# A change to a kernel

A Trainium2 kernel in raw Bass. Each change is traced through the code before it is run; then its result is given, and at the end why.

## The inputs

From the reference program:

~~~python
D_MODEL = 1024
BATCH = 1
SEQ = 256
DEPTH = 1
RW_HEAD_DIM = 64
RW_WIDTH = D_MODEL // 2
RW_HEADS = RW_WIDTH // RW_HEAD_DIM
RW_DECAY_RANK = 64
RW_ICLR_RANK = 64
RW_GATE_RANK = 128
RW_GN_EPS = 64e-5
RET_QK_DIM = 64
RET_QK_WIDTH = D_MODEL // 2
RET_HEADS = RET_QK_WIDTH // RET_QK_DIM
RET_V_DIM = 2 * RET_QK_DIM
RET_V_WIDTH = RET_HEADS * RET_V_DIM
RET_CHUNK = 128
ROPE_BASE = 10000.0
RET_GN_EPS = 1e-5
D_FF = 2816
CONV_WIDTH = 3
RMS_EPS = 1e-6
RW_SIZES = (RW_WIDTH, RW_WIDTH, RW_WIDTH, RW_DECAY_RANK, RW_ICLR_RANK, RW_GATE_RANK)
RET_SIZES = (RET_QK_WIDTH, RET_QK_WIDTH, RET_V_WIDTH, RET_V_WIDTH)
RW_COLS = sum(RW_SIZES)
RET_COLS = sum(RET_SIZES)
IN_SIZES = (RW_COLS, RET_COLS, D_MODEL, D_MODEL)
IN_COLS = sum(IN_SIZES)
DEPTH_2 = 2
N_A_LAYERS = DEPTH_2 // 2
N_B_LAYERS = DEPTH_2 - N_A_LAYERS
SSM_EXPAND = 2
D_INNER = SSM_EXPAND * D_MODEL
SSM_HEAD_DIM = 64
SSM_HEADS = D_INNER // SSM_HEAD_DIM
SSM_GROUPS = 4
SSM_HPG = SSM_HEADS // SSM_GROUPS
def setup_inputs(seed=0):
    out = dict(first_inputs(seed))
    for name, value in second_inputs(seed + 1).items():
        if name != "x":
            out[name + "_2"] = value
    return out
def setup_inputs(seed=0):
    import zlib
    import numpy as np
    out = dict(_drawn_inputs(seed))
    spreads = {}
    factors = {'rw_w2': 8.0,
     'rw_lnx_b': 8.0,
     'ffn_conv_b': 6.115,
     'ssm_conv_b_2': 3.968,
     'kv_norm_w_2': 8.0,
     'k_norm_w_2': 8.0,
     'attn_norm_w_2': 8.0,
     'q_norm_w_2': 8.0,
     'attn_sinks_2': 34.393,
     'ple_norm_w_2': 8.0}
    for name, (base, spread) in spreads.items():
        noise = np.random.default_rng([zlib.crc32(name.encode()), seed]).standard_normal(out[name].shape)
        drawn = base * np.exp(spread * noise) if base else spread * noise
        out[name] = jnp.asarray(drawn.astype(out[name].dtype))
    for name, factor in factors.items():
        out[name] = (out[name] * factor).astype(out[name].dtype)
    return out
~~~

## The kernel

This version passes the check below. Parts that the changes do not touch are left out, as marked.

~~~python
from contextlib import ExitStack
import numpy as np
import concourse.bass as bass
from concourse import mybir
F32 = mybir.dt.float32
F32R = mybir.dt.float32r
I32 = mybir.dt.int32
ALU = mybir.AluOpType
ACT = mybir.ActivationFunctionType
AX = mybir.AxisListType
P = 128
D = 1024
KT = D // P
T = 256
# ... lines 15 to 32 left out
    before = np.where(col > row, 0.0, NEG)
# ... lines 34 to 46 left out
def weight_units():
    out = []
    def turned(name, w, c0, cols):
        for j in range(cols // 256):
            out.append((f"{name}{j}", w, 0, KT, c0 + 256 * j, 256))
# ... lines 52 to 54 left out
    def deep(name, w, n):
        for t in range(0, n, 2):
            out.append((f"{name}{t // 2}", w, t * P, 2, 0, D))
    for j in RW:
        out.append((f"rw{j}", "w_in", 0, KT, 256 * j, 256))
    for n, name in enumerate(["q", "k", "v0", "v1", "g0", "g1", "s0", "s1", "s2", "s3"]):
        rows("r" + name, "w_in", 1792 + 512 * n)
    deep("brw", "w_branch_rw", 4)
    deep("bret", "w_branch_ret", 8)
    deep("wo", "w_out", 8)
    for j in range(11):
        for part, c0 in (("g", 0), ("v", 2816)):
            out.append((f"up{j}{part}", "ffn_w_up", 0, KT, c0 + 256 * j, 256))
    deep("dn", "ffn_w_down", 22)
    turned("xbc", "ssm_in_w_2", 2048, 3072)
    out.append(("dt", "ssm_in_w_2", 0, KT, 5120, 32))
# ... lines 71 to 73 left out
    def embed(m):
        out.append((f"pp{m}", f"ple_proj_w_2:{m}", 0, 2, 0, D))
# ... lines 76 to 92 left out
QUARTERS.update({"R": 2, ("scores", 0): 4, ("scores", 1): 4, "o": 6, "yT": 6, "end": 8})
# ... lines 94 to 114 left out
def build(nc, io, out, where, ncols):
    ctx = ExitStack()
    with ctx:
# ... lines 118 to 120 left out
        def sem(name):
            if name not in sems:
                sems[name] = ctx.enter_context(nc.semaphore(name))
            return sems[name]
# ... lines 125 to 131 left out
        postw = sb("postw", [P, D])
        rowp = sb("rowp", [P, 64 + 64 + 16 + 32 * 3])
        h = sb("h", [P, 2, D])
        xT = (sb("xT_upper", [P, KT, T], F32R), sb("xT_lower", [P, KT, T], F32R))
# ... lines 136 to 138 left out
        arena = sb("arena", [P, ARENA])
# ... lines 140 to 145 left out
        def ar(at, *shape, of=arena):
            n = int(np.prod(shape))
            v = of[:, at:at + n]
            if len(shape) == 2:
                v = v.rearrange("p (a b) -> p a b", a=shape[0])
            if len(shape) == 3:
                v = v.rearrange("p (a b c) -> p a b c", a=shape[0], b=shape[1])
            if len(shape) == 4:
                v = v.rearrange("p (a b c d) -> p a b c d", a=shape[0], b=shape[1], c=shape[2])
            return v
# ... lines 156 to 163 left out
        def two(at, at2, *shape):
            return ar(at, *shape, of=split_arena), ar(at2, *shape, of=split_arena)
        hs = ar(0, 2, D)
# ... lines 167 to 173 left out
        vrow, yrow = ar(17424, 2, 512), ar(5648, 2, 512)
# ... lines 175 to 178 left out
        ex, ex2, ex3 = ar(18960, 4, 256), ar(19984, 4, 256), ar(21008, 4, 256)
        lor = ar(22032, 2, 256)
        inv, invT, t1, lk = ar(23056, 8, P), ar(24080, 8, P), ar(25104, 8, P), ar(11280, 8, P)
        mid = ar(25616, 8)
        yrw = ar(16400, 4, T)
        yrwT = two(15376, 12304, 4, T)
        vr, gr = h, ar(2048, 2, D)
        sg = ar(21520, 2, 2, D)
        qT, kTr = ar(6672, 4, T), ar(7696, 4, T)
# ... lines 188 to 197 stand in the diff
        xbc = ar(6144, 24, T)
        cbm = ar(6144, 2, 512)
        xs = ar(12288, 2, 2048)
        cacc = ar(16384, 4, T)
        xd = ar(16384, 2, 2048)
        xdd = ar(20480, 2048)
        wT = ar(22528, 2, 8, P)
        eT2 = ar(24576, 2, 512)
# ... lines 206 to 208 left out
        ygT = two(16384, 20480, 16, T)
        prow, pT = ar(2048, 2, T), two(2560, 3072, 2, T)
        psg = ar(3584, 2, 512)
        xT2 = two(20480, 22528, KT, T)
        kvr = ar(4096, 2, 512)
        aq, ag = ar(5120, 2, D), ar(7168, 2, D)
        at1, at2 = ar(9216, 2, D), ar(11264, 2, D)
        aqr = ar(13312, 2, D)
        aqT = ar(15360, 2, 4, T)
        akT = ar(17408, 2, T)
        akr = ar(17920, 2, T)
        asb = ar(18432, 2, 512)
        aeT = ar(20480, 2, 512)
        ao = ar(21504, 2, D)
        aoT = two(9216, 11264, KT, T)
        ssq, rstd = sm(0, 4), sm(4, 4)
        mean, var, rs8 = sm(8, 2, 32), sm(72, 2, 32), sm(136, 2, 32)
# ... lines 226 to 273 left out
        def tiles(ap, n):
# ... lines 275 to 295 left out
        def emptied(eng, *keys):
            for key in keys:
                bank, n = use_of[key]
                eng.wait_ge(psum_emptied[bank], n)
# ... lines 300 to 307 left out
        def _(pe):
            mm = pe.matmul
            def turns(key, bank, ins):
                ps = take(pe, key, bank)
                for j, a in enumerate(ins):
                    m, n = a.shape
                    last = pe.transpose(ps[0:n, j * P:j * P + m], a, ident[0:m, 0:m])
                fill(last, key)
            def norm_turns(n):
                for i in range(2):
                    pe.wait_ge(sem("rows_scaled"), 2 * n + i + 1)
                    for q in range(2):
                        turns(("nT", n, i, q), (0 if n in (3, 5) else 4) + 2 * i + q, [hs[:, i, P * (4 * q + j):P * (4 * q + j + 1)]
# ... lines 321 to 325 left out
            def unit(name):
                n = index[name]
                pe.wait_ge(lowers, n + 1)
                return tiles(part(upper, PARTS, n), n), tiles(part(lower, LOADS, n), n)
# ... lines 330 to 338 left out
            every = slice(None)
            def turned(name, keys, banks, norm=None):
                w = unit(name)
                for c in range(2):
                    ps = take(pe, keys[c], banks[c])
                    for k in range(KT):
                        if norm is not None and c == 0 and k % 4 == 0:
                            xT_ready(norm, 2 + k // 2)
                        last = mm3(ps[:, 0:T], both(w, every, k, slice(c * P, c * P + P)), both(xT, every, k, every),
                                   k == 0, k == KT - 1)
                    fill(last, keys[c])
                used(name, key=keys[1])
            def deep_product(name, n, xt, key, banks, before={}):
                ps = {(i, f): take(pe, (key, i, f), banks + 2 * i + f) for i in range(2) for f in range(2)}
                for t in range(n):
                    if t in before:
                        before[t]()
                    if t % 2 == 0:
                        w = unit(f"{name}{t // 2}")
                    for i in range(2):
                        for f in range(2):
                            last = mm3(ps[i, f][:, :], both(xt, every, t, slice(i * P, i * P + P)),
                                       both(w, every, t % 2, slice(512 * f, 512 * f + 512)), t == 0, t == n - 1)
                            if t == n - 1:
                                fill(last, (key, i, f))
                    if t == n - 1:
                        used(f"{name}{t // 2}", key=(key, 1, 1))
                    elif t % 2:
                        used(f"{name}{t // 2}", last)
# ... lines 368 to 392 left out
            def dense(place):
                for m in range(*quarters[place]):
                    name, (half, r) = DENSE[m // 8], divmod(m % 8, 4)
                    i, kk = divmod(r, 2)
                    key = lambda t: (name, t)
                    if half == kk == 0:
                        dense_banks[i] = take(pe, key(i), 6 + i)
                    w = unit(f"{name}.{half}")
                    for k in (2 * kk, 2 * kk + 1):
                        last = mm3(dense_banks[i][:, :], both(xT, every, 4 * half + k, slice(i * P, i * P + P)),
                                   both(w, every, k, every), half + k == 0, half == 1 and k == 3)
                    if half and kk:
                        fill(last, key(i))
                    if i and kk:
                        used(f"{name}.{half}", *((last,) if half == 0 else (None, key(1))))
# ... lines 408 to 410 left out
            for m, j in enumerate(RW):
# ... lines 412 to 437 left out
                if m == 5:
                    pe.wait_ge(sem("knorm_wide"), 1)
                    for q in range(2):
                        ps = take(pe, ("kn", q), 4 + q)
                        for e in range(2):
                            p = 2 * q + e
                            for i in range(2):
                                last = mm(ps[:, T * e + P * i:T * e + P * i + P],
# ... lines 446 to 449 left out
            for q in range(2):
                ps = take(pe, ("bs", q), 4 + q)
                for e in range(2):
                    last = mm(ps[:, T * e:T * e + T], const("blk"), ex2[:, 2 * q + e, :], start=True, stop=True)
# ... lines 454 to 456 left out
            for i in range(2):
                turns(("vT", i), 2 + i, [pr[:, 8 + p, 1 + P * i:1 + P * i + P] for p in range(4)])
            dense("decayed")
            pe.wait_ge(sem("decayed"), 1)
            for n in range(2):
                if n == 0:
                    turns(("kbT", 0), 2, [kt[:, p, 0, :] for p in range(4)])
                    turns(("kbT", 1), 3, [bt[:, p, 0, :] for p in range(4)])
                for hd in range(8):
                    p, o = hd // 2, hd % 2
                    r = slice(64 * o, 64 * o + 64)
# ... lines 468 to 470 left out
                for o in range(2):
                    r = slice(64 * o, 64 * o + 64)
# ... lines 473 to 500 left out
                if n:
                    pe.wait_ge(sem("qk_rope"), 2)
                    for i in range(2):
                        turns(("qT", i), 2 * i, [qr[:, i, P * p:P * p + P] for p in range(4)])
                    for i in range(2):
                        turns(("kTr", i), 2 * i + 1, [kr[:, i, P * p:P * p + P] for p in range(4)])
# ... lines 507 to 528 left out
                for p in range(4):
                    if n:
                        mm(ps[:, P * p:P * p + P], zr[:, p, n, P:2 * P], s0[:, p, :], start=True, stop=False)
                    for o in range(2):
                        hd = 2 * p + o
                        c = slice(64 * hd, 64 * hd + 64)
# ... lines 535 to 537 left out
                if n == 0:
                    emptied(pe, ("kbT", 0), ("kbT", 1))
                    ps = take(pe, ("st",), 5)
                    for p in range(4):
                        c = slice(P * p, P * p + P)
# ... lines 543 to 546 left out
            def scores_of(n):
                for o in range(2):
                    r = slice(64 * o, 64 * o + 64)
# ... lines 550 to 574 left out
                    last = mm(ps[:, 256 * e:256 * e + 256], kr[:, 0, P * p:P * p + P], vr[:, 0, 256 * p:256 * p + 256],
                              start=True, stop=True)
                fill(last, ("R", g))
            dense("R")
            emptied(pe, ("qT", 0), ("qT", 1), ("kTr", 0), ("kTr", 1))
            scores_of(0)
            dense(("scores", 0))
            outputs_of(0)
            scores_of(1)
# ... lines 584 to 602 stand in the diff
            for i in range(2):
                for q in range(2):
                    turns(("mT", i, q), 4 + 2 * i + q, [mrow[:, i, P * (4 * q + j):P * (4 * q + j) + P] for j in range(4)])
            emptied(pe, *[("mT", i, q) for i in range(2) for q in range(2)])
            deep_product("wo", 8, mT, "wo", 0)
            norm_turns(1)
            for j in range(11):
                for v, name in enumerate("gv"):
                    b = 4 * (j % 2) + 2 * v
# ... lines 612 to 614 left out
            deep_product("dn", 22, actT, "dn", 0)
# ... lines 616 to 621 left out
            for i in range(2):
                for k in range(KT):
                    last = mm3(ps[:, 32 * i:32 * i + 32], both(xT, every, k, slice(i * P, i * P + P)),
                               both(w, every, k, every), k == 0, k == KT - 1)
# ... lines 626 to 635 left out
            for i in range(2):
                for q in range(4):
                    turns(("xsT", i, q), 6 + q % 2, [xbc[:, 4 * q + j, P * i:P * i + P] for j in range(4)])
            turns(("bR",), 6, [xbc[:, 16 + g, 0:P] for g in range(4)])
# ... lines 640 to 683 left out
            for i in range(2):
                for q in range(4):
                    turns(("gT", i, q), 6 + q % 2, [xs[:, i, P * (4 * q + j):P * (4 * q + j) + P] for j in range(4)])
            pe.wait_ge(sem("ygT_ready"), 8)
            def embedding_turns(m):
                pe.wait_ge(sem("p_landed"), 16 * (m + 1))
                turns(("pT", m), 7, [prow[:, i, P * k:P * k + P] for k in range(2) for i in range(2)])
            deep_product("so", 16, ygT, "so", 0, {13: lambda: embedding_turns(0)})
            def embed(m):
# ... lines 693 to 695 left out
                for f in range(2):
                    for i in range(2):
                        ps = take(pe, ("pp", m, f, i), 4 + 2 * f + i)
                        for k in range(2):
                            last = mm3(ps[:, :], both(pT, every, k, slice(i * P, i * P + P)),
                                       both(w, every, k, slice(512 * f, 512 * f + 512)), k == 0, k == 1)
# ... lines 702 to 718 left out
            def query_turns(u):
                pe.wait_ge(sem("aq_rows"), u + 1)
                for i in range(2):
                    turns(("aqT", i, u), 4 + i, [aqr[:, i, 512 * u + P * g:512 * u + P * g + P] for g in range(4)])
            def out_turns(i, q, units, bank):
                pe.wait_ge(sem("ao_rows"), units)
                turns(("aoT", i, q), bank, [ao[:, i, P * (4 * q + j):P * (4 * q + j) + P] for j in range(4)])
            ain_half(2, 0)
            pe.wait_ge(sem("ak_rows"), 1)
            turns(("akT",), 6, [akr[:, i, P * u:P * u + P] for u in range(2) for i in range(2)])
# ... lines 729 to 732 left out
            def scores(z):
                n, u, o, gh = UNITS[z]
                r = slice(64 * o, 64 * o + 64)
# ... lines 736 to 741 left out
            def unread(count, b):
                pe.wait_ge(psum_emptied[b], uses[b])
                for _ in range(count):
                    mm(PS[b][:, :], xT[0][:, 0, 0:P], xT[0][:, 0:2, :].rearrange("p a b -> p (a b)"), start=True, stop=True)
            def values(z):
# ... lines 747 to 750 left out
                turns(("eT", z), 4 + z % 2, [asb[:, z % 2, P * j:P * j + P] for j in range(4)])
# ... lines 752 to 850 left out
        def _(act):
            chain = [0]
            def link(ins):
                chain[0] += 1
                ins.then_inc(sem("act_chain"), 1)
                act.wait_ge(sem("act_chain"), chain[0])
# ... lines 857 to 868 left out
                    .then_inc(sem("operand_uppers"), 1)
# ... lines 870 to 879 left out
            def norm(n):
                for i in range(2):
# ... lines 882 to 888 left out
                    A(rstd[:, i:i + 1], ssq[:, i:i + 1], ACT.Sqrt, scale=1.0 / D, bias=eps6).then_inc(sem("root"), 1)
            def post_norm(key, count):
# ... lines 891 to 895 left out
                act.wait_ge(sem("post_sum"), count)
                A(rstd[:, 0:2], ssq[:, 0:2], ACT.Sqrt, scale=1.0 / D, bias=eps6).then_inc(sem("root2"), 1)
# ... lines 898 to 901 left out
            A(rstd[:, 3:4], eps6, ACT.Sqrt)
# ... lines 903 to 907 left out
            def dense(place):
                before, after = quarters[place]
                until = max(before, after - 3)
                for m in range(dense_at[0] + 1, until + 1):
                    name, r = DENSE[(m - 1) // 8], (m - 1) % 8 + 1
                    if r in (6, 8):
                        dense_out(name, 0 if r == 6 else 1)
                    if r in (4, 8):
                        split_to(f"{name}.{r // 4 - 1}", 2)
                dense_at[0] = max(dense_at[0], until)
            def dense_out(name, i):
# ... lines 919 to 923 left out
                elif name[1] == "g":
                    f = int(name[2])
                    copy(gr[:, i, 512 * f:512 * f + 512], (name, i), func=ACT.Silu)
# ... lines 927 to 930 left out
            for m, j in enumerate(RW):
                for c in (2 * j, 2 * j + 1):
                    ps = full(act, ("rw", c))
                    A(pr[:, c, 1:257], ps[:, 0:T], ACT.Identity, scale=keep[:, c:c + 1]).then_inc(sem("rw_kept"), 1)
# ... lines 935 to 939 left out
                if m == 2:
# ... lines 941 to 943 left out
                    for p in range(4):
                        ps = full(act, ("w", p))
                        empty(A(ld[:, p, :], ps[:, 0:T], ACT.Sigmoid, bias=pc("rw_w0", p)), ("w", p))
                        ps = full(act, ("a", p))
                        empty(A(av[:, p, :], ps[:, 0:T], ACT.Sigmoid, bias=pc("rw_a0", p)), ("a", p))
                if m == 3:
                    act.wait_ge(sem("knorm_in"), 1)
                    A(kroot[:, :, :], knorm[:, :, :], ACT.Sqrt).then_inc(sem("knorm_root"), 1)
                    for p in range(4):
                        copy(gT[:, p, :], ("g", p), T)
# ... lines 954 to 957 left out
                if m == 4:
                    act.wait_ge(sem("knorm_ready"), 1)
                    A(kwide.rearrange("p i (a b) -> p i a b", a=8), kroot.unsqueeze(3).broadcast_to([P, 2, 8, 64]), ACT.Copy) \
# ... lines 961 to 980 left out
            for n in range(2):
# ... lines 982 to 999 left out
                copy(sa[:], ("sa", n))
                dense(("sa", n))
                copy(yrow[:, n, :], ("y", n))
                dense(("y", n))
            dense("R")
            dense(("scores", 0))
            for n in range(2):
                for g in range(2):
# ... lines 1008 to 1028 stand in the diff
            split_to("bret3", 2)
            for i in range(2):
                for q in range(2):
                    upper_of(mT, ("mT", i, q), 4 * q, i)
            split_to("wo3", 1)
            post_norm("wo", 1)
            split_to("wo3", 2)
            norm(1)
            norm_upper(1)
# ... lines 1038 to 1041 left out
            for j in range(11):
                for c in range(4):
# ... lines 1044 to 1051 left out
                    A(acc[:, j % 2, c, :], ps[:, 0:T], ACT.Identity, bias=fcb(ch), scale=fcw(2, ch)) \
# ... lines 1053 to 1065 left out
            for c in range(24):
# ... lines 1067 to 1071 left out
                A(cacc[:, c % 4, :], ps[:, 0:T], ACT.Identity, bias=scb(c), scale=scw(3, c)).then_inc(sem("stap0"), 1)
# ... lines 1073 to 1108 left out
            for i in range(2):
                for g in range(4):
                    act.wait_ge(sem("yz_ready"), i + 1)
                    A(xd[:, i, 512 * g:512 * g + 512], xs[:, i, 512 * g:512 * g + 512], ACT.Square,
                      accum_out=mean[:, i, g:g + 1]).then_inc(sem("yg_sq"), 1)
            act.wait_ge(sem("yg_sq"), 8)
            A(var[:, :, 0:4], mean[:, :, 0:4], ACT.Sqrt, scale=1.0 / 512, bias=eps6).then_inc(sem("yg_root"), 1)
# ... lines 1116 to 1122 left out
                A(pT[0][:, :, :], ps[:, :].rearrange("p (a b) -> p a b", a=2), ACT.Copy).then_inc(sem("operand_uppers"), 1)
# ... lines 1124 to 1142 left out
            def head_rows(dst, sq, key, cols_):
                ps = full(act, key)
                A(sq, ps[:, 0:cols_], ACT.Square).then_inc(sem("hn_sq"), 1)
                empty(A(dst, ps[:, :], ACT.Copy), key)
            def head_root(count, m):
                act.wait_ge(sem("hn_in"), count)
                A(rs8[:, :, 0:m], var[:, :, 0:m], ACT.Sqrt).then_inc(sem("hn_root"), 1)
# ... lines 1150 to 1204 left out
        def _(ve):
            chain = [0]
            def link(ins):
                chain[0] += 1
                ins.then_inc(sem("ve_chain"), 1)
                ve.wait_ge(sem("ve_chain"), chain[0])
            TT, TS, STT = ve.tensor_tensor, ve.tensor_scalar, ve.scalar_tensor_tensor
            mul, add, sub, mx_ = ALU.mult, ALU.add, ALU.subtract, ALU.max
            def bc(a, *shape):
                return a.broadcast_to(list(shape))
# ... lines 1215 to 1226 left out
                ve.wait_ge(sem("operand_uppers"), lowered[0])
# ... lines 1228 to 1231 left out
            ve.nop().then_inc(sem("eps_set"), 1)
# ... lines 1233 to 1237 left out
            def norm(n, name, r0=0):
                for i in range(2):
                    ve.wait_ge(sem("root"), 2 * n + i + 1)
                    link(ve.reciprocal(rstd[:, i:i + 1], rstd[:, i:i + 1]))
                    TS(hs[:, i, :], h[:, i, :], rstd[:, i:i + 1], None, mul).then_inc(sem("rows_scaled"), 1)
# ... lines 1243 to 1270 left out
            def post_norm(key, n):
# ... lines 1272 to 1279 left out
                for i in range(2):
# ... lines 1281 to 1286 left out
                    TT(h[:, i, :], h[:, i, :], tmph[:, i, :], add).then_inc(sem("h_ready"), 1)
# ... lines 1288 to 1292 left out
            ve.nop().then_inc(sem("keep_ready"), 1)
# ... lines 1294 to 1296 left out
            def dense(place):
                before, after = quarters[place]
                until = max(before, after - 3)
                for m in range(dense_at[0] + 1, until + 1):
                    name, r = DENSE[(m - 1) // 8], (m - 1) % 8 + 1
                    if r in (4, 8):
                        split_to(f"{name}.{r // 4 - 1}", 2)
                dense_at[0] = max(dense_at[0], until)
            def angles():
# ... lines 1306 to 1319 left out
                link(TS(cosd[:, :, 32:64], angn[:, :, :], float(np.pi), -two_pi, ALU.is_gt, mul))
                link(TT(angn[:, :, :], angn[:, :, :], cosd[:, :, 32:64], add))
                TS(angn[:, :, :], angn[:, :, :], 3.1415925, -3.1415925, ALU.min, mx_).then_inc(sem("angles"), 1)
            def angle_rows():
                ve.wait_ge(sem("trig"), 2)
                link(ve.tensor_copy(cosd[:, :, 32:64], cosd[:, :, 0:32]))
                link(TS(sind[:, :, 0:32], sind[:, :, 32:64], -1.0, None, mul))
            for m, j in enumerate(RW):
                for c in ((13, 12) if m == 0 else (2 * j, 2 * j + 1)):
                    ps = full(ve, ("rw", c))
                    ve.wait_ge(sem("rw_kept"), 2 * m + 2)
                    ins = STT(out=pr[:, c, 2:257], in0=ps[:, 0:T - 1], scalar=pc("rw_mu", c), in1=pr[:, c, 2:257],
                              op0=mul, op1=add)
                    ins.then_inc(sem("shifted"), 1)
                for c in (2 * j, 2 * j + 1):
                    ve.wait_ge(sem("shifted"), 2 * m + 2)
                    empty(ve.nop(), ("rw", c))
# ... lines 1337 to 1342 left out
                if m == 3:
                    ps = full(ve, ("ss",))
                    empty(TS(knorm[:, :, :], ps[:, 0:16].rearrange("p (a b) -> p a b", a=2), 1e-24, None, mx_), ("ss",))
                    emptied(ve, ("ss",))
                    ve.nop().then_inc(sem("knorm_in"), 1)
                    emptied(ve, ("w", 0), ("w", 1), ("w", 2), ("w", 3))
                    for p in range(4):
                        for n in range(2):
                            c = slice(P * n, P * n + P)
                            ins = ve.tensor_tensor_scan(cc[:, p, c], bc(const("ones")[:, 0:1], P, P), ld[:, p, c], 0.0,
                                                        mul, add)
                            ins.then_inc(sem("scan"), 1)
                    ve.wait_ge(sem("knorm_root"), 1)
                    ve.reciprocal(kroot[:, :, :], kroot[:, :, :]).then_inc(sem("knorm_ready"), 1)
# ... lines 1357 to 1360 left out
                    link(TT(c4, c4, bc(mid.unsqueeze(2), P, 8, P), sub))
                    link(TT(ld[:, :, :], cc[:, :, :], ld[:, :, :], sub))
                    ve.nop().then_inc(sem("cum_ready"), 1)
                    TT(fcol[:, :], fcol[:, :], cc[:, :, 127], add).then_inc(sem("fcol_in"), 1)
                if m == 5:
                    for p in range(4):
                        ps = full(ve, ("kn", p // 2))
                        e = T * (p % 2)
                        ins = STT(out=kn[:, p, :], in0=k_[:, p, :], scalar=pc("rw_k_k", p), in1=ps[:, e:e + T],
# ... lines 1370 to 1391 left out
            for p in range(4):
                ps = full(ve, ("bs", p // 2))
                e = T * (p % 2)
                ins = TT(v_[:, p, :], v_[:, p, :], ps[:, e:e + T], mul)
# ... lines 1396 to 1401 left out
            def rope_tile(x, n, tab, t1_, t2_, dst):
                c = bc(cosd[:, tab, :].unsqueeze(1), P, n, 64)
                s1 = bc(sind[:, tab, 0:32].unsqueeze(1), P, n, 32)
                s2 = bc(sind[:, tab, 32:64].unsqueeze(1), P, n, 32)
# ... lines 1406 to 1408 left out
                link(TT(dst, t1_, t2_, add))
            def rope_piece(z):
# ... lines 1411 to 1416 left out
                ins = TT(v, v, bc(const(g).unsqueeze(2), P, 8, 64), mul)
# ... lines 1418 to 1422 left out
            for n in range(2):
                for hd in range(8):
# ... lines 1425 to 1427 left out
                    empty(TT(mats[:, hd, :, :].rearrange("p (a b) c -> p a (b c)", a=2),
                             ps[:, :].rearrange("p (a b) -> p a b", a=2), bc(both_masks.unsqueeze(1), P, 2, 2 * P), mul),
                          ("m", n, hd))
                emptied(ve, *[("m", n, hd) for hd in range(8)])
                ve.nop().then_inc(sem("mats_ready"), 8)
                iv = inv.rearrange("p (a o) c -> p a o c", o=2)
                for o in range(2):
                    ps = full(ve, ("L", n, o))
                    empty(TT(iv[:, :, o, :], four(ps), bc(const("off0L").unsqueeze(1), P, 4, P), mul), ("L", n, o))
                TT(invT[:, :, :], mats[:, :, 0, :], bc(const("off0").unsqueeze(1), P, 8, P), mul).then_inc(sem("inv_masked"), 1)
                emptied(ve, ("L", n, 0), ("L", n, 1))
                ve.wait_ge(sem("inv_masked"), n + 1)
                TT(inv[:, :, :], inv[:, :, :], bc(ident.unsqueeze(1), P, 8, P), add).then_inc(sem("inv_halves"), 1)
                ve.wait_ge(sem("inv_halves"), n + 1)
                TT(invT[:, :, :], invT[:, :, :], bc(ident.unsqueeze(1), P, 8, P), add).then_inc(sem("inv_start"), 1)
                dense(("L", n))
                ve.wait_ge(sem("inv_start"), n + 1)
                for k in range(1, LEVELS):
                    for q in range(2):
                        for key, dst in ((("x", n, k, q), inv), (("xt", n, k, q), invT)):
# ... lines 1448 to 1452 left out
                            empty(TT(d, d, four(ps), add), key)
# ... lines 1454 to 1465 left out
                if n == 0:
                    ps = full(ve, ("st",))
                    empty(TT(s0[:, :, :], four(ps), bc(const("blk").unsqueeze(1), P, 4, P), mul), ("st",))
                    emptied(ve, ("st",))
                    ve.wait_ge(sem("f_done"), 1)
                    for p in range(4):
                        ins = TS(s0[:, p, :], s0[:, p, :], fcol[:, p:p + 1], None, mul)
                        ins.then_inc(sem("s0c"), 1)
                    ve.wait_ge(sem("s0c"), 4)
# ... lines 1475 to 1504 stand in the diff
                    s1 = bc(sind[:, tab + i, 0:32].unsqueeze(1), P, n, 32)
                    s2 = bc(sind[:, tab + i, 32:64].unsqueeze(1), P, n, 32)
                    TT(t1_[:, i, :, :], x[:, i, :, :], c, mul)
                    TT(t2_[:, i, :, 0:32], x[:, i, :, 32:64], s1, mul)
                    link(TT(t2_[:, i, :, 32:64], x[:, i, :, 0:32], s2, mul))
            def rope(x, n, tab, t1_, t2_, dst):
                rope_products(x, n, tab, t1_, t2_)
                for i in range(2):
                    link(TT(dst[:, i, :, :], t1_[:, i, :, :], t2_[:, i, :, :], add))
            for g in range(2):
                ps = full(ve, ("R", g))
                empty(TT(rst[:, 2 * g:2 * g + 2, :], four(ps, 2), bc(const("blkret").unsqueeze(1), P, 2, 256), mul),
                      ("R", g))
            dense("R")
            for n in range(2):
                for o in range(2):
                    ps = full(ve, ("s", n, o))
                    if n:
                        full(ve, ("o", 0, 0))
                        full(ve, ("o", 0, 1))
                    for p in range(4):
                        hd = 2 * p + o
                        ins = STT(out=sT[:, hd, :], in0=ps[:, P * p:P * p + P], scalar=float(GAMMA[hd] ** -128.0),
                                  in1=incl, op0=mul, op1=mul)
# ... lines 1529 to 1541 stand in the diff
                    ins = TS(yrw[:, p, P * i:P * i + P], ps[:, P * p:P * p + P], pc("rw_lnx_w", p), pc("rw_lnx_b", p),
                             mul, add)
                empty(ins, ("yT", i))
# ... lines 1545 to 1562 stand in the diff
                    split_to(f"{name}.{r // 4 - 1}", 2)
            for f in range(4):
                for i in range(2):
                    emptied(ve, (f"rs{f}", i))
            for i in range(2):
                for q in range(2):
                    lower_of(oT, ("oT", i, q), 4 * q, i)
            split_to("bret3", 2)
            for i in range(2):
                for f in range(2):
                    c = slice(512 * f, 512 * f + 512)
                    ps = full(ve, ("brw", i, f))
                    empty(TT(mrow[:, i, c], ps[:, :], sg[:, i, 0, c], mul), ("brw", i, f))
            emptied(ve, *[("brw", i, f) for i in range(2) for f in range(2)])
            for i in range(2):
                for f in range(2):
                    c = slice(512 * f, 512 * f + 512)
                    ps = full(ve, ("bret", i, f))
                    empty(TT(mtmp, ps[:, :], sg[:, i, 1, c], mul), ("bret", i, f))
                    emptied(ve, ("bret", i, f))
                    link(TT(mrow[:, i, c], mrow[:, i, c], mtmp, add))
            ve.nop().then_inc(sem("merged"), 1)
# ... lines 1585 to 1591 left out
            def act_lower(j):
                for c in range(2):
                    ve.wait_ge(sem("actT_upper"), 2 * j + c + 1)
                    TT(actT[1][:, 2 * j + c, :], acc[:, j % 2, c, :], actT[0][:, 2 * j + c, :].bitcast(F32), sub) \
                        .then_inc(sem("act_ready"), 1)
            for j in range(11):
                b = j % 2
                for c in range(4):
# ... lines 1600 to 1606 left out
                    for tap in (1, 0):
                        sft = 2 - tap
                        a = acc[:, b, c, sft:T]
                        ins = STT(out=a, in0=ps[:, 0:T - sft], scalar=fcw(tap, ch), in1=a, op0=mul, op1=add)
# ... lines 1611 to 1622 left out
            for c in range(24):
# ... lines 1624 to 1627 left out
                for sft in (1, 2, 3):
                    a = cacc[:, c % 4, sft:T]
                    ins = STT(out=a, in0=ps[:, 0:T - sft], scalar=scw(3 - sft, c), in1=a, op0=mul, op1=add)
# ... lines 1631 to 1637 left out
            empty(TT(dtv[:, :, :], d2, bc(dtb.unsqueeze(1), P, 2, 32), add), ("dt",))
            emptied(ve, ("dt",))
            link(TS(acs[:, :, :], dtv[:, :, :], -1.0, None, mul))
            TT(adt[:, :, :], dtv[:, :, :], acs[:, :, :], ALU.min).then_inc(sem("dt_in"), 1)
            link(TS(dtv[:, :, :], dtv[:, :, :], 0.0, None, mx_))
            ve.wait_ge(sem("dt_log"), 1)
            link(TT(dtv[:, :, :], dtv[:, :, :], adt[:, :, :], add))
            link(TS(arow, arow, -1.0, None, mul))
            TT(adt[:, :, :], dtv[:, :, :], bc(arow.unsqueeze(1), P, 2, 32), mul).then_inc(sem("adt_ready"), 1)
# ... lines 1647 to 1649 left out
            empty(TT(tot, ps[:, 64:96], acs[:, 0, :], sub), ("ac",))
            emptied(ve, ("ac",))
            ve.nop().then_inc(sem("dte_in"), 1)
            hv = lambda a: a.rearrange("p (a b) -> p a b", a=32)
            for i in range(2):
                emptied(ve, *[("xsT", i, q) for q in range(4)])
                TT(hv(xd[:, i, :]), hv(xs[:, i, :]), bc(dtv[:, i, :].unsqueeze(2), P, 32, 64), mul) \
                    .then_inc(sem("xd_ready"), 1)
                if i == 0:
                    ve.wait_ge(sem("dte_done"), 2)
                    ve.wait_ge(sem("xd_ready"), 1)
                    TT(hv(xdd[:]), hv(xd[:, 0, :]), bc(dte.unsqueeze(2), P, 32, 64), mul).then_inc(sem("xd_ready"), 1)
            for i in range(2):
                link(TT(hv(xs[:, i, :]), hv(xs[:, i, :]), bc(dsk_.unsqueeze(2), P, 32, 64), mul))
            split_to("z1.1", 2)
            for n in range(2):
                ps = full(ve, ("cb", n))
                empty(TT(cbm[:, n, :].rearrange("p (a b) -> p a b", a=4), four(ps), bc(incl.unsqueeze(1), P, 4, P), mul),
                      ("cb", n))
            emptied(ve, ("cb", 0), ("cb", 1))
            def segs(z):
# ... lines 1671 to 1674 left out
                for e in range(4):
                    hd = 4 * u + e
                    ins = TS(eT2[:, z % 2, P * e:P * e + P], ps[:, P * e:P * e + P], acs[:, n, hd:hd + 1], 0.0, sub, ALU.min)
                empty(ins, ("bc", n, u))
                emptied(ve, ("bc", n, u))
                ve.nop().then_inc(sem("seg_ready"), 1)
            def weigh(z):
# ... lines 1682 to 1687 left out
                TT(wT[:, g % 2, 4 * (u % 2):4 * (u % 2) + 4, :], eT2[:, z % 2, :].rearrange("p (a b) -> p a b", a=4),
                   bc(cbm[:, n, P * g:P * g + P].unsqueeze(1), P, 4, P), mul).then_inc(sem("wT_ready"), 1)
            def join(z):
                n, g = divmod(z, 4)
                c = slice(512 * g, 512 * g + 512)
                ps = full(ve, ("yd", n, g))
                empty(TT(xs[:, n, c], xs[:, n, c], ps[:, :], add), ("yd", n, g))
                if n:
                    ps = full(ve, ("yo", g))
                    e8 = lambda a: a.rearrange("p (a b) -> p a b", a=8)
                    empty(TT(e8(xdd[:, c]), e8(ps[:, :]), bc(eac[:, 8 * g:8 * g + 8].unsqueeze(2), P, 8, 64), mul),
                          ("yo", g))
                    emptied(ve, ("yo", g), ("yd", n, g))
                    link(TT(xs[:, n, c], xs[:, n, c], xdd[:, c], add))
# ... lines 1702 to 1720 left out
            for i in range(2):
                v = xs[:, i, :].rearrange("p (a b) -> p a b", a=4)
                TT(v, v, bc(var[:, i, 0:4].unsqueeze(2), P, 4, 512), mul).then_inc(sem("yg_rows"), 1)
            for i in range(2):
                for q in range(4):
# ... lines 1726 to 1729 left out
                    ve.nop().then_inc(sem("yg_scaled"), 1)
            for i in range(2):
                for q in range(4):
                    ve.wait_ge(sem("yg_upper"), 4 * i + q + 1)
                    c = (slice(None), slice(4 * q, 4 * q + 4), slice(P * i, P * i + P))
                    TT(ygT[1][c], four(yg[:, i, q, :]), ygT[0][c].bitcast(F32), sub).then_inc(sem("ygT_ready"), 1)
            def embedding_lower(m):
                lowered[0] += 1
                ve.wait_ge(sem("operand_uppers"), lowered[0])
# ... lines 1739 to 1743 left out
            def plain_join(key):
                for i in range(2):
# ... lines 1746 to 1750 left out
                    ve.nop().then_inc(sem("h_ready"), 1)
            def embed(m):
# ... lines 1753 to 1755 left out
                for f in range(2):
                    split_to(f"pg{m}{f}.1", 2 - f)
                    for i in range(2):
# ... lines 1759 to 1764 left out
                        ve.nop().then_inc(sem("ple_used"), 1)
                        TT(h[:, i, c], h[:, i, c], tmph[:, i, c], add).then_inc(sem("out_ready") if m else sem("ple_joined"), 1)
                        if m == 0 and f:
                            ve.wait_ge(sem("ple_joined"), z + 1)
                            ve.nop().then_inc(sem("h_ready"), 1)
# ... lines 1770 to 1773 left out
            def norm_sums(n, sq, count, scale):
                ve.wait_ge(sem("hn_sq"), 2 * count)
                for i in range(2):
                    link(ve.tensor_reduce(var[:, i, 0:n], sq[:, i, :, :], AX.X, add))
                TS(var[:, :, 0:n], var[:, :, 0:n], scale / 64, scale * 1e-6, mul, add).then_inc(sem("hn_in"), 1)
            def norm_apply(x, n, w, count):
                ve.wait_ge(sem("hn_root"), count)
# ... lines 1781 to 1805 left out
            ve.nop().then_inc(sem("ak_rows"), 1)
# ... lines 1807 to 1815 left out
            def softmax_in(z):
# ... lines 1817 to 1829 left out
                TT(dsk[:, z % 2, 0:nh], sinks[:, hd:hd + nh], m, add).then_inc(sem("sub_ready"), 1)
            def softmax_out(z):
# ... lines 1832 to 1839 left out
                rows_ = ao[:, n, 64 * hd:64 * hd + 64 * nh]
# ... lines 1841 to 1844 left out
                TT(rows_, rows_, ag[:, n, 64 * hd:64 * hd + 64 * nh], mul).then_inc(sem("ao_rows"), 1)
# ... lines 1846 to 1882 left out
~~~

## The check

Each version is built for the chip and then run in the instruction-level simulator with its race detector on. The run must end, and the outputs must be finite and agree with the reference within bounds. A version can fail by a data race, a semaphore race, a deadlock, NaN or inf, wrong values, a read of memory that it has not written, or a refusal by the build. The simulator fills memory that was never written with NaN and refuses most reads of bytes that still belong to an earlier tile.

## Change 1, to the kernel above

~~~diff
--- before.py
+++ after.py
@@ -188,10 +188,10 @@
         sT = ar(25104, 8, P)
         rst = ar(11280, 4, T)
         orow = ar(13328, 2, D)
-        oT = two(2048, 4096, KT, T)
+        oT = two(17424, 4096, KT, T)
         ro = lora
         mrow, mT = ar(13328, 2, D), two(9232, 11280, KT, T)
-        mtmp = ar(17424, 512)
+        mtmp = ar(19472, 512)
         actT = two(2048, 7680, 22, T)
         acc = ar(13312, 2, 4, T)
         zrow = ar(2048, 2, 2048)
@@ -584,19 +584,19 @@
             dense(("scores", 1))
             outputs_of(1)
             dense("o")
-            pe.wait_ge(sem("y_rows"), 1)
+            pe.wait_ge(sem("y_rows"), 2)
             for i in range(2):
                 turns(("yT", i), 2 + i, [yrow[:, i, P * p:P * p + P] for p in range(4)])
             dense("yT")
             dense("end")
-            def o_turns():
-                pe.wait_ge(sem("o_rows"), 1)
-                for i in range(2):
-                    for q in range(2):
-                        turns(("oT", i, q), 4 + 2 * i + q,
-                              [orow[:, i, P * (4 * q + j):P * (4 * q + j) + P] for j in range(4)])
+            def o_turns(i):
+                pe.wait_ge(sem("o_rows"), i + 1)
+                for q in range(2):
+                    turns(("oT", i, q), 4 + 2 * i + q,
+                          [orow[:, i, P * (4 * q + j):P * (4 * q + j) + P] for j in range(4)])
             pe.wait_ge(sem("yrwT_ready"), 1)
-            deep_product("brw", 4, yrwT, "brw", 0, {2: o_turns})
+            o_turns(0)
+            deep_product("brw", 4, yrwT, "brw", 0, {3: lambda: o_turns(1)})
             emptied(pe, *[("oT", i, q) for i in range(2) for q in range(2)])
             deep_product("bret", 8, oT, "bret", 4)
             pe.wait_ge(sem("merged"), 1)
@@ -1008,21 +1008,23 @@
                     copy(orow[:, n, 512 * g:512 * g + 512], ("o", n, g))
                 if n == 0:
                     dense(("scores", 1))
+            def norm_root(count, i, m):
+                act.wait_ge(sem("gn_var"), count)
+                A(rs8[:, i:m, 0:8], var[:, i:m, 0:8], ACT.Sqrt).then_inc(sem("gn_root"), 1)
             dense("o")
-            act.wait_ge(sem("gn_var"), 1)
-            A(rs8[:, :, 0:8], var[:, :, 0:8], ACT.Sqrt).then_inc(sem("gn_root"), 1)
+            norm_root(1, 0, 2)
             dense("yT")
-            dense("end")
+            norm_root(2, 0, 1)
             act.wait_ge(sem("yrw_ready"), 1)
             A(yrwT[0][:, :, :], yrw[:, :, :], ACT.Copy).then_inc(sem("yrwT_upper"), 1)
+            dense("end")
+            norm_root(3, 1, 2)
             for m in range(dense_at[0] + 1, 81):
                 name, r = DENSE[(m - 1) // 8], (m - 1) % 8 + 1
                 if r in (6, 8):
                     dense_out(name, 0 if r == 6 else 1)
                 if r in (4, 8):
                     split_to(f"{name}.{r // 4 - 1}", 2)
-            act.wait_ge(sem("gn_var"), 2)
-            A(rs8[:, :, 0:8], var[:, :, 0:8], ACT.Sqrt).then_inc(sem("gn_root"), 1)
             for i in range(2):
                 for q in range(2):
                     upper_of(oT, ("oT", i, q), 4 * q, i)
@@ -1475,30 +1477,26 @@
                     ve.nop().then_inc(sem("state_ready"), 1)
                 dense(("sa", n))
                 dense(("y", n))
-            pumps = []
-            def pump():
-                if pumps:
-                    dense(pumps.pop(0))
-            def centre(rows_, n, w, eps, sqbuf, count):
-                x = rows_[:, :, 0:n * w].rearrange("p i (a b) -> p i a b", a=n)
-                sq = sqbuf[:, :, 0:n * w].rearrange("p i (a b) -> p i a b", a=n)
-                for i in range(2):
+            def centre(x, sq, tiles, n, w, eps, count):
+                for i in tiles:
                     ins = ve.tensor_reduce(mean[:, i, 0:n], x[:, i, :, :], AX.X, add)
                 link(ins)
-                link(TS(mean[:, :, 0:n], mean[:, :, 0:n], 1.0 / w, None, mul))
-                pump()
-                for i in range(2):
-                    link(TT(x[:, i, :, :], x[:, i, :, :], bc(mean[:, i, 0:n].unsqueeze(2), P, n, w), sub))
-                pump()
-                for i in range(2):
-                    link(TT(sq[:, i, :, :], x[:, i, :, :], x[:, i, :, :], mul))
-                pump()
-                for i in range(2):
-                    link(ve.tensor_reduce(var[:, i, 0:n], sq[:, i, :, :], AX.X, add))
-                TS(var[:, :, 0:n], var[:, :, 0:n], 1.0 / w, eps, mul, add).then_inc(sem("gn_var"), 1)
+                both_ = slice(tiles[0], tiles[-1] + 1)
+                link(TS(mean[:, both_, 0:n], mean[:, both_, 0:n], 1.0 / w, None, mul))
+                for i in tiles:
+                    ins = TT(x[:, i, :, :], x[:, i, :, :], bc(mean[:, i, 0:n].unsqueeze(2), P, n, w), sub)
+                link(ins)
+                for i in tiles:
+                    ins = TT(sq[:, i, :, :], x[:, i, :, :], x[:, i, :, :], mul)
+                link(ins)
+                for i in tiles:
+                    ins = ve.tensor_reduce(var[:, i, 0:n], sq[:, i, :, :], AX.X, add)
+                link(ins)
+                TS(var[:, both_, 0:n], var[:, both_, 0:n], 1.0 / w, eps, mul, add).then_inc(sem("gn_var"), 1)
                 ve.wait_ge(sem("gn_root"), count)
-                link(ve.reciprocal(rs8[:, :, 0:n], rs8[:, :, 0:n]))
-                return x
+                link(ve.reciprocal(rs8[:, both_, 0:n], rs8[:, both_, 0:n]))
+            def by_head(a, w):
+                return a[:, :, 0:8 * w].rearrange("p i (a b) -> p i a b", a=8)
             def rope_products(x, n, tab, t1_, t2_):
                 for i in range(2):
                     c = bc(cosd[:, tab + i, :].unsqueeze(1), P, n, 64)
@@ -1529,13 +1527,21 @@
                     empty(ins, ("s", n, o))
                 dense(("scores", n))
             emptied(ve, ("y", 0), ("y", 1))
-            x = centre(yrow, 8, 64, 64e-5, ar(19472, 2, 512), 1)
-            for i in range(2):
-                ins = TT(x[:, i, :, :], x[:, i, :, :], bc(rs8[:, i, 0:8].unsqueeze(2), P, 8, 64), mul)
-                ins.then_inc(sem("yn"), 1)
-            ve.wait_ge(sem("yn"), 2)
-            ve.nop().then_inc(sem("y_rows"), 1)
+            x = by_head(yrow, 64)
+            centre(x, by_head(ar(19472, 2, 512), 64), (0, 1), 8, 64, 64e-5, 1)
+            for i in range(2):
+                TT(x[:, i, :, :], x[:, i, :, :], bc(rs8[:, i, 0:8].unsqueeze(2), P, 8, 64), mul).then_inc(sem("y_rows"), 1)
             dense("o")
+            def output_norm(i):
+                emptied(ve, ("o", i, 0), ("o", i, 1))
+                x = by_head(orow, P)
+                centre(x, by_head(ar(19472, 2, D), P), (i,), 8, P, 1e-5, 2 + i)
+                link(TT(x[:, i, :, :], x[:, i, :, :], bc(rs8[:, i, 0:8].unsqueeze(2), P, 8, P), mul))
+                for f in range(2):
+                    emptied(ve, (f"rg{f}", i))
+                TT(orow[:, i, :], orow[:, i, :], gr[:, i, :], mul).then_inc(sem("o_rows"), 1)
+            output_norm(0)
+            dense("yT")
             for i in range(2):
                 ps = full(ve, ("yT", i))
                 for p in range(4):
@@ -1545,18 +1551,10 @@
             emptied(ve, ("yT", 0), ("yT", 1))
             link(TT(yrw[:, :, :], yrw[:, :, :], v_, add))
             TT(yrw[:, :, :], yrw[:, :, :], gT[:, :, :], mul).then_inc(sem("yrw_ready"), 1)
-            dense("yT")
+            dense("end")
             ve.wait_ge(sem("yrwT_upper"), 1)
             TT(yrwT[1][:, :, :], yrw[:, :, :], yrwT[0][:, :, :].bitcast(F32), sub).then_inc(sem("yrwT_ready"), 1)
-            emptied(ve, ("o", 1, 0), ("o", 1, 1), ("o", 0, 0), ("o", 0, 1))
-            pumps += ["end"]
-            x = centre(orow, 8, P, 1e-5, ar(19472, 2, D), 2)
-            for i in range(2):
-                link(TT(x[:, i, :, :], x[:, i, :, :], bc(rs8[:, i, 0:8].unsqueeze(2), P, 8, P), mul))
-            for f in range(2):
-                for i in range(2):
-                    emptied(ve, (f"rg{f}", i))
-            TT(orow[:, :, :], orow[:, :, :], gr[:, :, :], mul).then_inc(sem("o_rows"), 1)
+            output_norm(1)
             for m in range(dense_at[0] + 1, 81):
                 name, r = DENSE[(m - 1) // 8], (m - 1) % 8 + 1
                 if r in (4, 8):
~~~

### Trace

**1. The diff in order.**
- Layout: `oT` upper moves from arena 2048 to 17424 (KT·T = 2048 words, so 17424..19472). Its lower half stays at 4096..6144. `mtmp` moves from 17424 to 19472..19984.
- PE: waits `y_rows` ≥ 2. `o_turns(i)` waits `o_rows` ≥ i+1. Tile 0 (banks 4, 5) is turned before `brw`, and tile 1 (banks 6, 7) at t = 3 rather than at t = 2.
- ACT: three `norm_root` calls on row slices. `dense("end")` moves behind the `yrwT_upper` copy.
- VE: `centre` takes a tile list and fewer links. `output_norm(0)` comes before `dense("yT")`, and `output_norm(1)` after `yrwT_ready`. The pumps are gone.

**2. Handshake `gn_var`/`gn_root`.** VE increments `gn_var` in the y norm, in `output_norm(0)` and in `output_norm(1)`, and waits for `gn_root` 1, 2, 3 (`2 + i`). ACT waits for 1, 2, 3 with slices 0:2, 0:1, 1:2. VE's `both_` is slice(0,2), (0,1), (1,2), so the rows match. One engine increments each semaphore, and neither can run ahead because each increment follows the other's wait.

**3. Fewer links in `centre`.** Does one link after a two-trip loop cover trip 0? The VectorE queue is strict FIFO, as the Trainium skill's PSUM page states, and its Vector page says a next op that is held does not start until the pipe empties, and that this gap is not a data-visibility fence. The wait on trip 1's completion therefore also comes after trip 0's. Mean reduce → scale → subtract → square → reduce → `TS(var)`: each arrow has a `link`, including the new `link(ins)` before `TS`. `reciprocal` is linked before the multiply, and in `output_norm` the multiply is linked before the `gr` multiply.

**4. Removed `yn` wait.** The two y multiplies now raise `y_rows` themselves, and PE waits for 2, so both tiles of `yrow` are covered. ACT's second root overwrites `rs8[:, 0]`, which the y multiply reads. ACT first waits for `gn_var` 2, raised by a VE instruction several linked steps later. Ordered.

**5. Dense positions.** The last loop ends at `81`, so 80 quarters end at "end". From the printed sizes 4, 6, 6, 8: scores 1 is 56..60, "o" 60..66, "yT" 66..72, "end" 72..80. With `until = max(before, after - 3)`, the engines go to 57, 63, 69, 77. In "yT" ACT handles m = 64 (`dense_out(rs1, 1)`, a split) and m = 68 (a split). In "end" it handles 70, 72 and 76.

**6. Deadlock question.** VE now waits for `gn_root` 2 before its own `dense("yT")`, while ACT gives it only after `dense("yT")`. Can ACT need something VE splits there?
- ACT's m = 64 needs PE quarter index 63, in PE's "o".
- ACT's m = 68 needs at most index 67, the last of unit `rs2.0`, which PE starts at index 64.
- Must VE split `rs2.0` in `dense("yT")`? In the before version VE ran `full(ve, ("yT", i))` before that call, and PE reached those turns only after index 65 of the same unit. Hence its lower half was already made earlier on VE, and `dense("o")` on VE is not moved past any new wait.
- Index 66 needs the yT turns first, which need `y_rows` = 2, raised before `output_norm(0)`. It also takes bank 7, freed by ACT at m = 64.

The body of `split_to` is left out; nothing printed makes ACT's side wait for VE. No cycle appears.

**7. Onward.** VE raises `o_rows` 1, runs m = 64 and 68, then reads yT and raises `yrw_ready`. ACT waits there before "end". PE at index 72 takes bank 6, freed by ACT at m = 70, now after `yrw_ready`. Nothing VE does before `yrw_ready` needs index 72: m = 68 needs 67. VE's "end" needs at most index 75, and ACT's m = 70 and 72 free both banks, since `yrwT_upper` needs only `yrw_ready`. ACT reaches `norm_root(3)` after m = 76, while VE raises `gn_var` 3 after its own m = 76. Both proceed.

**8. PE tail.** `o_turns(0)` needs `o_rows` 1, older than `yrwT_ready`. `brw` takes banks 0–3, the yT banks among them emptied before `yrwT_ready`. At t = 2 unit `brw1` may depend on VE's m = 76, ahead of `output_norm(1)`, which waits for ACT's `orow` copies, `gn_root` 3 and past rg copies. At t = 3, `o_rows` 2 is raised by that same norm. Banks 6 and 7 are freed by ACT at m = 78 and 80, before `upper_of(oT)`. The turns use other banks than the open `brw` sums, so the accumulation bits of `brw` are untouched.

**9. New `oT` upper, 17424..19472.** Neighbours: `yrw` is 16400..17424 and ends exactly at its start; the square buffer starts at 19472. `vrow` (17424..18448) and `ex` (18960..19984) overlap it. ACT writes `oT` only after a filled oT bank, which follows PE's wait for `yrwT_ready`, and so follows the y rows and everything computed from `vrow` and `ex`. Some arena names are left out, but those feeding y are finished by the same chain.

**10. Why it moved, and `gr`.** `gr` is 2048..4096. `output_norm(1)` reads `gr[:, 1]` while ACT could already be storing tile 0 of `oT`, since ACT does not wait for `o_rows`. At the new address these do not meet. `oT` lower is written by VE itself, after `output_norm(1)`; its overlap with `yrow` (5648..6672) is past the yT turns.

**11. Square buffer and `mtmp`.** `output_norm(0)` uses 19472..20496, the y norm's bytes, on the same engine behind linked reduces. `output_norm(1)` uses 20496..21520, stopping at `sg` (21520). `mtmp` at 19472..19984 is VE-only, written after both norms; it clears `oT` while `bret` tile 1 still reads it.

**12. `orow` and `mrow`.** `output_norm(i)` waits for both `("o", i, ·)` copies by ACT. `mrow` reuses those bytes only after `lower_of(oT)` for both tiles, which needs the filled turns, so PE has read them.

**13. Weighing.** No fault is found. The riskiest new dependence is VE's wait for `gn_root` 2 ahead of its own `dense("yT")`; PE's use of `rs2.0` before the yT turns closes it. The riskiest new access is ACT's store into 17424..19472, closed by `pe.wait_ge(sem("yrwT_ready"), 1)` ahead of the turns. The remaining doubt lies in the omitted `split_to` and arena lines. The forecast is that the version should pass.

Verdict before the run: it passes the check (chance of passing: 86 in 100).

### Result

The version passed the check. It also gave the right result on a Trainium2 chip.

## Why change 1 passed

A near version failed with a data race:

~~~text
RaceCondition: Single-core race (core 0)
READ(arena) without proper synchronization with prior op WRITE(split_arena_50) which is Activation instruction #151, but this READ is only synchronized with Activation instructions through #146.
Prior Instruction I-6643 : ACT Activation wait:S[psum_full5]>=28 out=[dt.float32r@split_arena_50_set+3072:[[26128, 128], [256, 4], [1, 128]]] in=[dt.float32@bank5_set:[[512, 128], [1, 512]], 0, 1, 0] func=ActivationFunctionType.Copy  update:S[operand_uppers]++1
[cut]
~~~

From that version to this one:

~~~diff
--- before.py
+++ after.py
@@ -189,8 +189,8 @@
         rst = ar(11280, 4, T)
         orow = ar(13328, 2, D)
-        oT = two(2048, 4096, KT, T)
+        oT = two(17424, 4096, KT, T)
         ro = lora
         mrow, mT = ar(13328, 2, D), two(9232, 11280, KT, T)
-        mtmp = ar(17424, 512)
+        mtmp = ar(19472, 512)
         actT = two(2048, 7680, 22, T)
         acc = ar(13312, 2, 4, T)
~~~

The most fragile place is the upper half of `oT`, because output tiles are now turned one at a time. PE turns tile 0 once `yrwT_ready` is raised and `o_rows` has reached 1, while `output_norm(1)` may not yet have run `TT(orow[:, i, :], orow[:, i, :], gr[:, i, :], mul)`. ACT's `norm_root(3, 1, 2)` waits only for `gn_var` 3, which VE raises before that read.

`gr = ar(2048, 2, D)` puts `gr[:, 1]` at 3072..4096. `oT = two(17424, 4096, KT, T)` keeps ACT's stores at 17424..19472, and `mtmp = ar(19472, 512)` stays clear of them.

The near version had `oT = two(2048, 4096, KT, T)`. Its message names an ACT write at `split_arena_50_set+3072` from `bank5`: that is 2048 + 4·256, tile 0, q = 1, exactly where `gr[:, 1]` begins. The reading instruction is not named; it is likely this `gr` multiply.

Before the change, the old address was safe because one multiply read all of `gr` before raising `o_rows`, and PE waited for that ahead of any `oT` turn. The deciding rule, that overlapping accesses by two engines, at least one of them a write, need an ordering wait, is shown by the message and by the Trainium skill's overview of independent engines.

The trace in hindsight. The forecast was right. Step 10 decided it: it names `gr[:, 1]` against ACT's store of tile 0, and the new address as the remedy; the near version's message fits that. Recounted: `oT` upper 17424..19472, squares up to 21520, `dense` stops at 57, 63, 69 and 77. Steps 5 to 8 rest partly on the left-out `split_to` and `DENSE` order, and step 9 on left-out arena names. The pass settles, in the simulator for this version, the doubt about VE waiting for `gn_root` 2 before its `dense("yT")`, and the hidden arena neighbours; the correct result on the chip was a separate run.

To carry over. When a handoff is split per tile so a consumer may start on tile 0 early, check in words whether the consumer's output lies over an operand that the producer still reads for tile 1.
